# A change to a kernel

A Trainium2 kernel in raw Bass. Each change is traced through the code before it is run; then its result is given, and at the end why.

## The inputs

From the reference program:

~~~python
D_MODEL = 2048
BATCH = 1
SEQ = 256
DEPTH = 1
D_HGRN = D_MODEL // 2
HGRN_HEAD_DIM = 128
HGRN_HEADS = D_HGRN // HGRN_HEAD_DIM
D_CONV = D_MODEL - D_HGRN
D_MIX = D_HGRN + D_CONV
CONV_WIDTH = 3
CHUNK = 64
D_FF = -(-8 * D_MODEL // (3 * 256)) * 256
EPS = 1e-6
SPLIT_SIZES = (D_HGRN, D_HGRN, D_HGRN, D_HGRN, D_HGRN, D_CONV, D_CONV, D_CONV)
D_IN_PROJ = sum(SPLIT_SIZES)
SPLIT_OFFSETS = [int(o) for o in np.cumsum(SPLIT_SIZES)[:-1]]
N_HEADS_MLA = 8
Q_LORA_RANK = 512
KV_LORA_RANK = 512
QK_NOPE_DIM = 128
QK_ROPE_DIM = 64
QK_HEAD_DIM = QK_NOPE_DIM + QK_ROPE_DIM
V_HEAD_DIM = 128
MLA_WIDTH = N_HEADS_MLA * V_HEAD_DIM
N_HEADS_SB = 8
SB_HEAD_DIM = 128
SB_WIDTH = N_HEADS_SB * SB_HEAD_DIM
D_FF_2 = -(-8 * D_MODEL // (3 * 256)) * 256
D_IN = Q_LORA_RANK + KV_LORA_RANK + QK_ROPE_DIM + 3 * SB_WIDTH + 2 * D_MODEL
Q_BLOCK = 128
ROPE_THETA = 10000.0
_drawn_inputs = setup_inputs
def setup_inputs(seed=0):
    out = dict(first_inputs(seed))
    for name, value in second_inputs(seed + 1).items():
        if name != "x":
            out[name + "_2"] = value
    return out
def setup_inputs(seed=0):
    import zlib
    import numpy as np
    out = dict(_drawn_inputs(seed))
    spreads = {}
    factors = {'hgrn_norm_w': 6.934,
     'ffn_norm_w': 4.356,
     'final_norm_w': 2.677,
     'g_norm1_2': 7.138,
     'g_norm2_2': 4.209,
     'g_q_latent_2': 8.0,
     'g_kv_latent_2': 8.0,
     'g_q_head_2': 8.0,
     'g_k_head_2': 8.0}
    for name, (base, spread) in spreads.items():
        noise = np.random.default_rng([zlib.crc32(name.encode()), seed]).standard_normal(out[name].shape)
        drawn = base * np.exp(spread * noise) if base else spread * noise
        out[name] = __import__('jax').numpy.asarray(drawn.astype(out[name].dtype))
    for name, factor in factors.items():
        out[name] = (out[name] * factor).astype(out[name].dtype)
    return out
~~~

## The kernel

This version passes the check below. Parts that the changes do not touch are left out, as marked.

~~~python
from contextlib import ExitStack
import numpy as np
import concourse.bass as bass
from concourse import mybir
P = 128
S = 256
D = 2048
KT = D // P
EPS = 1e-6
BIG = -1.0e30
ALU = mybir.AluOpType
ACT = mybir.ActivationFunctionType
# ... lines 13 to 16 left out
RAW = 4
# ... lines 18 to 26 left out
KB = 1024
# ... lines 28 to 37 left out
class Tok:
# ... lines 39 to 43 left out
    def at(self):
        return self.queue.sem, self.queue.values[self.index]
class DmaTok:
# ... lines 47 to 51 left out
    def at(self):
        return self.sem, self.value
class Queue:
# ... lines 55 to 61 left out
    def do(self, fn, waits, cost=0.0, dma_sem=None):
        waits = list(waits) + self.held
# ... lines 64 to 78 left out
    def emit(self, eng):
        seen = {}
        for (fn, waits, dma_sem), counted in zip(self.ops, self.counted):
            for t in waits:
                sem, value = t.at()
# ... lines 84 to 94 left out
        self.t, self.r, self.free = t, r, []
# ... lines 96 to 98 left out
    def get(self, n=1):
        while len(self.items) < n:
            yield
        out = [self.items.pop(0) for _ in range(n)]
        return out[0] if n == 1 else out
    def put(self, slot, *toks):
        slot.free = list(toks)
# ... lines 106 to 110 left out
        self.tp = {}
# ... lines 112 to 115 left out
class Block:
    def __init__(self, tag, name, nb, groups, lhs, done, kts=None):
        self.tag, self.name, self.nb, self.groups = tag, name, nb, groups
        self.lhs, self.done = lhs, done
        self.kts = kts or [4 * g + i for g in groups for i in range(4)]
def two_block_kernel(nc, a, out, cut=None):
    ctx = ExitStack()
    with ctx:
# ... lines 124 to 128 left out
        def at(name, shape, dt, offset):
            assert offset + nbytes(shape) <= nc.sbuf_usable_end, (name, offset)
            return nc.alloc_sbuf_tensor_at(name, shape, dt, offset=offset)
# ... lines 132 to 135 left out
        def new(name, shape, dt=F32):
            return at(name, shape, dt, take(nbytes(shape)))
# ... lines 138 to 142 left out
        x = at("x", [P, 2, D], F32, x_at)
        hH = new("hH", [P, KT, S], F32R)
        hL = new("hL", [P, KT, S], F32R)
        ident = new("ident", [P, P])
# ... lines 147 to 154 left out
        adaF = new("adaF", [P, 96])
# ... lines 156 to 158 left out
        for i in range(NTMP):
            o = take(2 * KB)
            tmps.append(Slot(at(f"tmp{i}", [P, 512], F32, o), at(f"tmpr{i}", [P, 512], F32R, o)))
        tmp = Slots(tmps)
        ada_at = take(4 * KB)
        adacc = [at(f"adacc{i}", [P, 512], F32, ada_at + 2 * KB * i) for i in range(2)]
        arena = top[0]
        def ara(name, shape, dt=F32):
            return at(name, shape, dt, take(nbytes(shape)))
        mix_at = top[0]
        mH = ara("mH", [P, KT, S], F32R)
        mL = ara("mL", [P, KT, S], F32R)
        xT = at("xT", [P, KT, S], F32, mix_at)
        x0 = at("x0", [P, 2, D], F32, mix_at + 16 * KB)
        Qx = at("Qx", [P, 2, 1024], F32, x_at)
        Kx = at("Kx", [P, 2, 1024], F32, x_at + 8 * KB)
        qT = ara("qT", [P, 1024])
        TA = ara("TA", [P, 2048])
        TB = ara("TB", [P, 1024])
        ST = ara("ST", [P, 2, 4, P])
        sx_at = top[0]
        SX = ara("SX", [P, 2, 4, P])
        KC = at("KC", [P, 1024], F32, sx_at)
        Vv = ara("Vv", [P, 2, 512])
        Gg = ara("Gg", [P, 2, 512])
        U = ara("U", [P, 4, S + 2])
        msk = ara("msk", [P, 7, P], I32)
        top[0] = arena
        aH_at = top[0]
        aH = ara("aH", [P, 24, S], F32R)
        aL_at = top[0]
        aL = ara("aL", [P, 24, S], F32R)
        for t3, w, name in ((aH, whi, "xhi"), (aL, wlo, "xlo")):
            for i, kt in enumerate((20, 0, 4, 8)[:SPARE]):
                w.append(at(f"{name}{i}", [P, 2, 512], F32R, (aL_at if t3 is aL else aH_at) + kt * KB))
        fwB = ara("fwB", [P, D])
        gtB = ara("gtB", [P, D])
        top[0] = arena
        r1 = top[0]
        qn = ara("qn", [P, 8, S])
        kn = ara("kn", [P, 8, S])
        qr = ara("qr", [P, 8, S])
        kr = ara("kr", [P, 4, S])
        vm = ara("vm", [P, 2, 1024])
        yaH = at("yaH", [P, 8, S], F32R, r1)
        yaL = at("yaL", [P, 8, S], F32R, r1 + 8 * KB)
        ybH = at("ybH", [P, 8, S], F32R, r1 + 16 * KB)
        ybL = at("ybL", [P, 8, S], F32R, r1 + 24 * KB)
        ya_at = top[0]
        ya = ara("ya", [P, 8, S])
        r3 = top[0]
        qs = ara("qs", [P, 8, S])
        ks = ara("ks", [P, 8, S])
        vs = ara("vs", [P, 2, 1024])
        gl_at = [r1 + 32 * KB, ya_at, ya_at + 4 * KB] + [r3 + 4 * KB * i for i in range(5)]
        gl = [at(f"gl{i}", [P, 2, 512], F32, o) for i, o in enumerate(gl_at)]
        cqH = at("cqH", [P, 4, S], F32R, r3)
        cqL = at("cqL", [P, 4, S], F32R, r3 + 4 * KB)
        ckH = at("ckH", [P, 4, S], F32R, r3 + 8 * KB)
        ckL = at("ckL", [P, 4, S], F32R, r3 + 12 * KB)
        amask = at("amask", [P, 2, 384], F32, ada_at)
        banks = [ctx.enter_context(nc.psum_tensor(f"bank{i}", [P, 512], F32)) for i in range(8)]
        accs = [Acc([Slot(banks[2 * i]), Slot(banks[2 * i + 1])]) for i in range(2)]
        pst = Slots([Slot(b) for b in banks[4:]])
        PE = Queue(sem("s_pe"))
        AC = Queue(sem("s_act"))
        VE = Queue(sem("s_dve"))
        PO = Queue(sem("s_pool"))
        SP = Queue(sem("s_sp"))
        def mm(o, lhsT, rhs, start, stop, waits=()):
            n = int(np.prod(o.shape[1:]))
            cost = n / 2390.0 if lhsT.dtype == F32R else max(4 * n / 2390.0, 0.218)
            return PE.do(lambda e: e.matmul(o, lhsT, rhs, start=start, stop=stop), waits, cost)
        def tr(o, i, waits=(), n=P):
            return PE.do(lambda e: e.transpose(o, i, ident[0:n, 0:n]), waits, 0.109)
        def act(o, i, func, waits=(), bias=0.0, scale=1.0, accum=None, n=512):
            cost = 0.1 + n * 8.4e-4 + (0.15 if accum is not None else 0.0)
            if accum is None:
                return AC.do(lambda e: e.activation(o, i, func, bias=bias, scale=scale), waits, cost)
            return AC.do(lambda e: e.activation(o, i, func, bias=bias, scale=scale, accum_out=accum), waits, cost)
        def acopy(o, i, waits=(), n=512):
            return AC.do(lambda e: e.copy(o, i), waits, 0.1 + n * 8.4e-4)
        def tt(o, p, q, op, waits=(), n=512):
            return VE.do(lambda e: e.tensor_tensor(o, p, q, op), waits, 0.08 + n * 1.05e-3)
        def stt(o, p, s, q, op0, op1, waits=(), n=512):
            return VE.do(lambda e: e.scalar_tensor_tensor(o, p, s, q, op0, op1), waits, 0.08 + n * 1.05e-3)
        def ts(o, p, s1, s2, op0, op1=None, waits=(), n=512):
            if op1 is None:
                return VE.do(lambda e: e.tensor_scalar(o, p, s1, None, op0), waits, 0.08 + n * 8e-4)
            return VE.do(lambda e: e.tensor_scalar(o, p, s1, s2, op0, op1), waits, 0.08 + n * 8e-4)
        def red(o, i, op, waits=(), n=512):
            return VE.do(lambda e: e.tensor_reduce(o, i, AX_X, op), waits, 0.08 + n * 1.05e-3)
        def recip(o, i, waits=()):
            return VE.do(lambda e: e.reciprocal(o, i), waits, 0.1)
        def vset(o, value, waits=()):
            return VE.do(lambda e: e.memset(o, value), waits, 0.1)
        def ppow(o, i, p, waits=()):
            return PO.do(lambda e: e.tensor_tensor(o, i, p, ALU.pow), waits, 0.35 + 0.17 * int(o.shape[-1]))
        def load(queue, o, i, s, value, waits=()):
            queue.do(lambda e: e.dma_start(o, i), waits, dma_sem=s)
            return DmaTok(s, value)
        def fence():
            return [Tok(q, len(q.ops) - 1, q.clock) for q in (PE, AC, VE, PO) if q.ops]
        def join(toks):
            for q in (PE, AC, VE, PO, SP):
# ... lines 264 to 297 left out
        VECS = load(AC, vec[:, :], a["vec"], sem("s_vec"), 16)
        s_late = sem("s_late")
        LATE = DmaTok(s_late, 64)
        s_ident = sem("s_ident")
        CONST = DmaTok(s_ident, 16)
        def load_late():
            load(SP, msk[:, :, :].rearrange("p a b -> p (a b)"), a["msk"], s_late, 0)
            load(SP, grope[:, :, :].rearrange("p a b -> p (a b)"), a["grope"].partition_broadcast(P), s_late, 0)
            load(SP, posi[:, :], a["pos"], s_late, 0)
            load(SP, freq[:, :], a["freq"].partition_broadcast(P), s_late, 0)
# ... lines 308 to 315 left out
        def sc(b, n=1):
            return stat[:, b:b + n]
# ... lines 318 to 321 left out
        def rsqrt(o, i, n, div, waits):
            t = ts(sc(i, n), sc(i, n), 1.0 / div, EPS, ALU.mult, ALU.add, waits, n=n)
# ... lines 324 to 326 left out
        def small_vectors():
# ... lines 328 to 333 left out
            T_LB.append(ts(sc(b_om, 16), sc(b_lb, 16), -1.0, 1.0, ALU.mult, ALU.add, [t], n=16))
# ... lines 335 to 339 left out
        after_unit = {}
        def issue():
            while len(unit_tok) < len(unit_src):
# ... lines 343 to 350 left out
                if u == 0:
                    for i in range(2):
                        sl = slice(512 * i, 512 * i + 512)
                        FIRST.append(load(SP, dst[:, sl], a[name][k][:, sl], sem(f"s_first{i}"), 16))
                    load_xT(1)
                    unit_tok.append(load(SP, dst[:, 1024:2048], a[name][k][:, 1024:2048], s_raw[0], 16))
                    load_xT(2)
                    continue
                unit_tok.append(load(SP, dst, a[name][k], s_raw[u % RAW], 16 * (u // RAW + 1), w))
                if u in after_unit:
                    after_unit[u]()
# ... lines 362 to 367 left out
        def ada_unit(j, g, u):
# ... lines 369 to 375 left out
            for k in range(4):
                src, ccol = raw[u % RAW][:, k, :], sc(b_c + 4 * g + k)
                if t is None:
                    t = ts(slot.t[:, :], src, ccol, None, ALU.mult, None, [unit_tok[u]] + T_C + slot.free)
                else:
                    t = stt(slot.t[:, :], src, ccol, slot.t[:, :], ALU.mult, ALU.add, [unit_tok[u], t])
# ... lines 382 to 387 left out
        def ada_sum(j, slot, t):
# ... lines 389 to 398 left out
            t1 = tt(v4(lo.t), v4(b.t), ident[:, :].unsqueeze(1).to_broadcast([P, 4, P]), ALU.mult, [tp, CONST])
            pst.put(b, t1)
            o = adaF[:, 4 * j:4 * j + 4]
            t2 = red(o, v4(lo.t), ALU.add, [t1])
            tmp.put(lo, t2)
            ada_ready[j] = tt(o, o, vc("b_ada", 4 * j, 4), ALU.add, [t2], n=4)
        def transposed(pieces, waits):
            yield from ripe(*waits)
            b = yield from pst.get()
            for k, src in enumerate(pieces):
                t = tr(b.t[:, P * k:P * k + P], src, list(waits) + [CONST] + b.free)
            return b, t
        def split_scaled(pieces, waits, n=S):
            for oh, _, src, scale in pieces:
                ta = act(oh, src, ACT.Copy, waits, scale=scale, n=n)
            for oh, ol, src, scale in pieces:
                t = stt(ol, src, scale, f(oh), ALU.mult, ALU.subtract, [ta], n=n)
            return t
        def split(oh, ol, src, waits, n=512):
            ta = acopy(oh, src, waits, n=n)
            return tt(ol, src, f(oh), ALU.subtract, [ta], n=n)
        def lhs_of(hi, lo, toks):
            return lambda kt, m: (hi[:, kt, :], lo[:, kt, :], toks.get((kt, m), toks.get(kt)))
# ... lines 422 to 425 left out
        XT_AT = (0, 2, 4, 8, 12, 16)
# ... lines 427 to 429 left out
        def load_xT(i):
            sl = slice(XT_AT[i], XT_AT[i + 1])
            t = load(SP, xT[:, sl, :], a["xT"][:, sl, :], s_x[i], 16)
            for kt in range(XT_AT[i], XT_AT[i + 1]):
                xT_tok[kt] = t
        X0 = []
        def load_x0(m):
            X0.append(load(SP, x0[:, m, :], a["x"][:, m, :], s_x0[m], 16))
        def stat_x0():
# ... lines 439 to 446 left out
            t = red(sc(b_r1, 2), sc(ssq, 8).rearrange("p (a b) -> p a b", a=2), ALU.add, [t], n=8)
            R1.append(rsqrt(b_r1, b_r1, 2, D, [t]))
        def prep_h1(k0, n=4):
            for kt in range(k0, k0 + n):
                h1Tok[kt] = split_scaled([(hH[:, kt, :], hL[:, kt, :], xT[:, kt, :], vc("attn_norm_w", kt))],
                                         [xT_tok[kt], VECS])
# ... lines 453 to 455 left out
        def evac_mix(kind, g):
            def go(acc, tp):
# ... lines 458 to 467 left out
                if kind in ("i", "gate"):
                    for m in range(2):
                        r = sc(b_r1 + m)
                        if kind == "i":
                            t = act(Vv[:, m, :], cs[m].t[:, :], ACT.Copy, w, scale=r)
                        else:
                            t = act(Gg[:, m, :], cs[m].t[:, :], ACT.Sigmoid, w, scale=r)
# ... lines 475 to 480 left out
                for m in range(2):
                    r, s = sc(b_r1 + m), ss[m]
                    if kind == "q":
                        t = act(s.t[:, :], cs[m].t[:, :], ACT.Sigmoid, [tp, R1[0]] + s.free, scale=r)
                        t = stt(s.t[:, :], cs[m].t[:, :], r, s.t[:, :], ALU.mult, ALU.mult, [t])
                    else:
                        t = act(s.t[:, :], cs[m].t[:, :], ACT.Copy, [tp, R1[0]] + s.free, scale=r)
                    acc.done(m, t)
                    toks.append(t)
                src, toks = toks, []
                for m in range(2):
                    b, t = yield from transposed([ss[m].t[:, P * k:P * k + P] for k in range(4)], [src[m]])
# ... lines 493 to 497 left out
                    elif kind in ("ff", "fb"):
                        z = int(kind == "ff")
                        act(tok_half(TA[:, 1024 * z:1024 * z + 1024], m), bv, ACT.Sigmoid, [t] + again)
                        t = act(tok_half(Kx[:, 1 - z, :], m), bv, ACT.Sigmoid, [], scale=-1.0)
# ... lines 502 to 506 left out
                    else:
# ... lines 508 to 512 left out
                        ty = split(mH[:, k:k + 4, P * m:P * m + P], mL[:, k:k + 4, P * m:P * m + P], v4(ys.t), [t])
                        tmp.put(ys, ty)
                        toks.append(ty)
                    pst.put(b, t)
                    toks.append(t)
                if kind in ("ff", "fb"):
                    z = int(kind == "ff")
                    yield
                    for hd in range(4):
                        col = (0 if z else 8) + 4 * g + hd
                        sl = slice(S * hd, S * hd + S)
                        o, k = TA[:, 1024 * z:1024 * z + 1024][:, sl], Kx[:, 1 - z, sl]
                        ts(o, o, sc(b_om + col), sc(b_lb + col), ALU.mult, ALU.add, [toks[-1]] + T_LB, n=S)
                        t = ts(k, k, sc(b_om + col), None, ALU.mult, None, [], n=S)
# ... lines 527 to 529 left out
                if kind == "b":
                    for kt in range(8 + 4 * g, 12 + 4 * g):
                        mixTok[kt] = toks[-2]
                G[kind] = toks
            return go
        def conv(g, toks):
            G = grp[g]
            G["y"] = {}
            for m in range(2):
                s = yield from tmp.get()
                ws = []
                for i in range(4):
                    kt = 4 * g + i
                    o = s.t[:, P * i:P * i + P]
                    sh = [U[:, i, P * m + d:P * m + d + P] for d in range(3)]
                    t = ts(o, sh[0], vc("conv_w", kt), None, ALU.mult, None, toks + T_U + s.free, n=P)
                    t = stt(o, sh[1], vc("conv_w", 8 + kt), o, ALU.mult, ALU.add, [t], n=P)
                    t = stt(o, sh[2], vc("conv_w", 16 + kt), o, ALU.mult, ALU.add, [t], n=P)
# ... lines 548 to 557 left out
        def hgrn(g):
# ... lines 559 to 569 left out
            upd.append(tt(KC[:, :], Kx[:, 0, :], Kx[:, 1, :], ALU.add, w + (G0["sx_free"] if g else []), n=1024))
# ... lines 571 to 636 left out
            if g == 1:
                X1.append(load(SP, x[:, :, :], a["x"], s_x1, 16, G["x_free"]))
# ... lines 639 to 646 left out
            for m in range(2):
                b = bs[m]
                for hd in range(4):
                    sl = slice(P * hd, P * hd + P)
                    mm(b.t[:, sl], ST[:, m, hd, :], Vv[:, m, sl], True, False,
                       [scores[0], scores[1]] + sx + G["i"] + b.free)
                    tp = mm(b.t[:, sl], SX[:, 1 - m, hd, :], Vv[:, 1 - m, sl], False, True)
                yield
                t = act(ss[m].t[:, :], b.t[:, :], ACT.Square, [tp] + ss[m].free)
                outs.append(red(sc(b_o + 4 * m, 4), v4(ss[m].t), ALU.add, [t]))
# ... lines 657 to 665 left out
            for p2 in range(2):
# ... lines 667 to 669 left out
                k0 = 4 * g + 2 * p2
                t = split_scaled([(mH[:, k0 + i, :], mL[:, k0 + i, :], b.t[:, S * i:S * i + S],
                                   vc("hgrn_norm_w", k0 + i)) for i in range(2)], [tp])
                pst.put(b, t)
                mixTok[k0] = mixTok[k0 + 1] = t
# ... lines 675 to 680 left out
        def resid1(j):
            def go(acc, tp):
                while not X1:
                    yield
                sl = slice(512 * j, 512 * j + 512)
                tv, ta = [], []
                for m in range(2):
                    c = acc.slots[m].t
                    tv.append(tt(x[:, m, sl], x[:, m, sl], c[:, :], ALU.add, [tp] + X1))
                    ta.append(act(c[:, :], x[:, m, sl], ACT.Square, [tv[m]], accum=sc(ssq + 4 * m + j)))
                    acc.done(m, ta[m])
                x_tok[j] = tv
                if j == 3:
                    t = red(sc(b_r2, 2), sc(ssq, 8).rearrange("p (a b) -> p a b", a=2), ALU.add, ta, n=8)
                    R2.append(rsqrt(b_r2, b_r2, 2, D, [t]))
                for p2 in range(2):
                    k0 = 4 * j + 2 * p2
                    b, tp = yield from transposed([x[:, m, P * kt:P * kt + P] for kt in (k0, k0 + 1)
# ... lines 699 to 701 left out
                    t = split_scaled([(hH[:, k0 + i, :], hL[:, k0 + i, :], b.t[:, S * i:S * i + S],
                                       vc("ffn_norm_w", k0 + i)) for i in range(2)], [tp])
                    pst.put(b, t)
                    h2Tok[k0] = h2Tok[k0 + 1] = t
            return go
        PARTS = ((0, 6), (6, 11))
        def ffn_blocks(tag, w_gu, w_dn, lhs, factor, first, last):
            blocks = []
            for part, (f0, f1) in enumerate(PARTS):
                toks, gates = {}, {}
                def gate(j, gates=gates):
                    def go(acc, tp):
# ... lines 714 to 717 left out
                        for m in range(2):
# ... lines 719 to 722 left out
                            else:
                                r = sc(b_r2 + m)
                                t = act(s.t[:, :], c[:, :], ACT.Sigmoid, [tp, factor[0]] + s.free, scale=r)
# ... lines 726 to 729 left out
                def up(j, gates=gates, toks=toks, f0=f0):
                    def go(acc, tp):
# ... lines 732 to 742 left out
                        k0 = 4 * (j - f0)
                        for m in range(2):
# ... lines 745 to 748 left out
                            sl = slice(P * m, P * m + P)
                            t = split(aH[:, k0:k0 + 4, sl], aL[:, k0:k0 + 4, sl], v4(b.t), [t])
                            pst.put(b, t)
                        for k in range(4):
                            toks[k0 + k] = t
                    return go
                for j in range(f0, f1):
                    blocks.append(Block(f"{tag}.gate{j}", w_gu, j, range(4), lhs, gate(j)))
                    blocks.append(Block(f"{tag}.up{j}", w_gu, 11 + j, range(4), lhs, up(j)))
                for j in range(4):
                    blocks.append(Block(f"{tag}.down{part}.{j}", w_dn, j, range(f0, f1), lhs_of(aH, aL, toks),
                                        (first, last)[part](j), list(range(4 * (f1 - f0)))))
            return blocks
        def add_x(j):
            def go(acc, tp):
                sl = slice(512 * j, 512 * j + 512)
                x_tok[j] = []
                for m in range(2):
                    t = tt(x[:, m, sl], x[:, m, sl], acc.slots[m].t[:, :], ALU.add, [tp])
# ... lines 768 to 778 left out
        def load_fw():
            FW.append(load(SP, fwB[:, :], a["final_norm_w"].partition_broadcast(P), s_fw, 16, fence()))
        def fin1(j):
            def go(acc, tp):
                sl = slice(512 * j, 512 * j + 512)
                tr3 = []
                for m in range(2):
# ... lines 786 to 788 left out
                    c, o = acc.slots[m].t, x[:, m, sl]
                    t = tt(s.t[:, :], o, c[:, :], ALU.add, [acc.tp[m]] + s.free)
                    ta = act(c[:, :], s.t[:, :], ACT.Square, [t], accum=sc(b_ss + 8 * m + j))
                    tv = tt(o, s.t[:, :], fwB[:, sl], ALU.mult, [t] + FW)
# ... lines 793 to 802 left out
                    t = red(sc(b_mm + 2 * m, 2), sc(b_ss + 8 * m, 8).rearrange("p (a b) -> p a b", a=2), ALU.add,
                            [tb], n=8)
                    t1 = ts(sc(b_r34 + m), S0, EPS / D, EPS * EPS, ALU.mult, ALU.add, [t], n=1)
                    t1 = stt(sc(b_r34 + m), S1, 1.0 / D, sc(b_r34 + m), ALU.mult, ALU.add, [t1], n=1)
                    t1 = ppow(sc(b_r34 + m), sc(b_r34 + m), sc(b_half), [t1, T_HALF])
                    t = ts(sc(b_r3 + m), S0, 1.0 / D, EPS, ALU.mult, ALU.add, [t], n=1)
                    tr3.append(ppow(sc(b_r3 + m), sc(b_r3 + m), sc(b_half), [t]))
                    if m == 0:
                        while not all(i in ada_ready for i in range(8)):
                            yield
                        tA = stt(sc(b_A1, 16), adaF[:, 16:32], 1.0, vc("g_norm1", 0, 16), ALU.add, ALU.mult,
                                 [ada_ready[i] for i in range(8)], n=16)
                        H = spread(b_r34, b_A1, 0, tA, h3Tok)
# ... lines 816 to 820 left out
                for i in range(4):
                    for m in range(2):
                        o = x[:, m, 512 * i:512 * i + 512]
                        X2.append(act(o, o, ACT.Copy, tr3 + H.state["rest"], scale=sc(b_r3 + m)))
                    yield
            return go
        class spread:
            def __init__(self, b_r, b_A, sh, tA, toks):
                self.b_r, self.b_A, self.sh, self.tA, self.toks = b_r, b_A, sh, tA, toks
                self.state = {}
                self.read = []
            def __call__(self, m, tr_):
                spawn(self.first(m, tr_), True)
            def scaled(self, s, m, j, tr_, by_act):
                o = x[:, m, 512 * j:512 * j + 512]
                if by_act:
                    t = act(s.t[:, :], o, ACT.Copy, [tr_] + s.free, scale=sc(self.b_r + m))
                else:
# ... lines 839 to 853 stand in the diff
                t2 = tt(lo, z, f(hi), ALU.subtract, [t1], n=2 * n)
                pst.put(b, t)
                tmp.put(aux, t2)
                for i in range(2):
                    for m in ms:
                        self.toks[k0 + i, m] = t2
                return tp
            def first(self, m, tr_):
                while m and 0 not in self.state:
                    yield
                ss = yield from tmp.get(2)
# ... lines 865 to 871 stand in the diff
                    while m == 0 and p >= FIRST_PIECES - 1 and (p >= FIRST_PIECES) + 1 > self.state.get("next", 0):
                        yield
                self.state[m] = tr_
                if m == 1:
                    spawn(self.rest(), True)
            def rest(self):
                while 0 not in self.state:
                    yield
                for j in range(2, 4):
                    ss = yield from tmp.get(2)
                    ty = [self.scaled(ss[m], m, j, self.state[m], m == 0) for m in range(2)]
                    for p in range(2):
                        tp = yield from self.piece(4 * j + 2 * p, (0, 1),
                                                   [ss[m].t[:, S * p + P * i:S * p + P * i + P] for i in range(2)
                                                    for m in range(2)], ty)
                        yield
                    for s in ss:
                        tmp.put(s, tp)
                self.state["rest"] = self.read
        ROPE = []
        def rope_tables():
# ... lines 893 to 903 left out
            for i, quarter in enumerate((0.0, 0.0, 0.25, 0.25)):
                z = slice(32 * i, 32 * i + 32)
                A, K = ang.t[:, z], k.t[:, z]
                t0 = ts(A, freq[:, :], sc(pf + i % 2), None, ALU.mult, None, [t, LATE] + ang.free + k.free, n=32)
                u = ts(K, A, float(1 / (2 * np.pi)), quarter, ALU.mult, ALU.add, [t0], n=32)
                u = ts(K, K, magic, None, ALU.add, None, [u], n=32)
                u = ts(K, K, -magic, -quarter, ALU.add, ALU.add, [u], n=32)
                for cc in (c1, c2, c3):
                    u = stt(A, K, -cc, A, ALU.mult, ALU.add, [u], n=32)
                us.append(ts(A, A, lim, -lim, ALU.min, ALU.max, [u], n=32))
# ... lines 914 to 919 left out
            for i, dst in enumerate((sind, cosd)):
                t = ts(dst[:, :, 0:32], dst[:, :, 32:64], (-1.0, 1.0)[i], None, ALU.mult, None, [u], n=64)
            ROPE.append(t)
        def rotate(o, src, aux, m, heads, waits):
            def bc(t):
                return t[:, m, :].unsqueeze(1).to_broadcast([P, heads, 64])
            def part(ap, i):
# ... lines 927 to 929 left out
            for i in range(2):
                sn = sind[:, m, 32 * i:32 * i + 32].unsqueeze(1).to_broadcast([P, heads, 32])
                ws.append(tt(part(aux, i), part(src, 1 - i), sn, ALU.mult, waits + ROPE, n=n // 2))
            t = tt(o, src, bc(cosd), ALU.mult, ws + waits, n=n)
            return tt(o, o, aux, ALU.add, ws + [t], n=n)
        cqTok, ckTok = {}, {}
        M = {}
        def latent(hi, lo, gname, toks):
            def go(acc, tp):
                ss = yield from tmp.get(2)
                b_i, b_r = cols(2), cols(2)
                src = []
# ... lines 942 to 948 left out
                for m in range(2):
                    src.append(act(ss[m].t[:, :], ss[m].t[:, :], ACT.Copy, [t], scale=sc(b_r + m)))
                for p2 in range(2):
                    b, tp = yield from transposed([ss[m].t[:, P * k:P * k + P] for k in (2 * p2, 2 * p2 + 1)
                                                   for m in range(2)], src)
                    yield
                    k0 = 2 * p2
                    t = split_scaled([(hi[:, k0 + i, :], lo[:, k0 + i, :], b.t[:, S * i:S * i + S],
                                       vc(gname, k0 + i)) for i in range(2)], [tp])
                    pst.put(b, t)
                    toks[k0] = toks[k0 + 1] = t
# ... lines 960 to 963 left out
        def evac_kpe(acc, tp):
# ... lines 965 to 977 left out
            src = s1.t[:, 0:P].rearrange("p (a b) -> p a b", a=2)
            t = tt(src, b.t[:, 0:P].rearrange("p (a b) -> p a b", a=2),
# ... lines 980 to 984 left out
            for m in range(2):
                ws.append(rotate(kpe[:, m:m + 1, :], src[:, m:m + 1, :],
# ... lines 987 to 991 left out
        def evac_qrope(acc, tp):
# ... lines 993 to 1001 left out
            for m in range(2):
                s, o = ss[m], ss[2 + m]
                t = act(o.t[:, :], s.t[:, :], ACT.Square, [tc[m]] + o.free)
                tss = red(sc(b_qss + 8 * m, 8), v8(o.t), ALU.add, [t])
# ... lines 1006 to 1008 left out
                aux = yield from tmp.get()
                t = rotate(v8(o.t), v8(s.t), v8(aux.t), m, 8, [t, tss] + aux.free)
                tmp.put(aux, t)
# ... lines 1012 to 1015 left out
        def evac_nope(which, n):
# ... lines 1017 to 1019 left out
            def go(acc, tp):
# ... lines 1021 to 1027 left out
                aux = yield from tmp.get()
                t = None
                for m in range(2):
                    t = act(aux.t[:, :], ss[m].t[:, :], ACT.Square, [tc[m]] + ([t] if t else aux.free))
                    t = red(sc(b_i + 4 * m, 4), v4(aux.t), ALU.add, [t])
                    tr_.append(t)
                    yield
                tmp.put(aux, t)
                src = []
                for m in range(2):
                    o = sc(b_i + 4 * m, 4)
                    if which == "q":
                        while "qrot" not in M:
                            yield
                        t = tt(o, o, sc(b_qss + 8 * m + 4 * n, 4), ALU.add, [tr_[m]] + M["qrot"][m][1], n=4)
                    else:
                        while "kpe" not in M:
                            yield
                        t = ts(o, o, sc(b_kss + m), None, ALU.add, None, [tr_[m]] + M["kpe"], n=4)
# ... lines 1047 to 1050 left out
                    src.append(t)
                    yield
                for m in range(2):
                    b, tp = yield from transposed([ss[m].t[:, P * k:P * k + P] for k in range(4)], [src[m]])
                    tmp.put(ss[m], tp)
                    yield
                    t = act(dst[:, 4 * n:4 * n + 4, P * m:P * m + P], v4(b.t), ACT.Copy, [tp], scale=gcol)
# ... lines 1058 to 1062 left out
        def rope_heads(which):
# ... lines 1064 to 1066 left out
            for m in range(2):
# ... lines 1068 to 1078 left out
                sl = slice(P * m, P * m + P)
                if which == "q":
                    o = qr[:, :, sl].rearrange("p (a two) t -> p a two t", two=2)
                    acopy(o[0:64, :, 0, :], v4(b.t)[0:64], [tp] + M["qr0"])
                    t = acopy(o[64:128, :, 1, :], v4(b.t)[64:128], [])
                else:
                    t = acopy(kr[:, :, sl], v4(b.t), [tp])
# ... lines 1086 to 1088 left out
        def evac_plain(dst, n, key):
            def go(acc, tp):
                for m in range(2):
                    t = acopy(dst[:, m, 512 * n:512 * n + 512], acc.slots[m].t[:, :], [tp])
                    acc.done(m, t)
                M[key, n] = [t]
                return
                yield
            return go
# ... lines 1098 to 1101 left out
        def values(tail, s, v, h, waits, n_slots):
# ... lines 1103 to 1108 left out
            sl = slice(P * h, P * h + P)
            mm(b.t[:, 0:S], v[:, 0, sl], s.t[:, 0:S], True, False, [t] + M[n_slots, h // 4] + b.free)
            tp = mm(b.t[:, P:S], v[:, 1, sl], s.t[:, S:384], False, True)
# ... lines 1112 to 1114 left out
        def mla_head(h):
# ... lines 1116 to 1127 left out
            t = stt(s.t[:, 0:384], b.t[:, 0:384], float(192.0 ** -0.5), amask[:, 0, :], ALU.mult, ALU.add,
# ... lines 1129 to 1132 left out
            t = ts(sc(mx, 2), sc(mx, 2), -1.0, None, ALU.mult, None, [t], n=2)
            yield
            act(s.t[:, 0:P], s.t[:, 0:P], ACT.Exp, [t], bias=sc(mx), accum=sc(sm), n=P)
            t = act(s.t[:, P:384], s.t[:, P:384], ACT.Exp, [], bias=sc(mx + 1), accum=sc(sm + 1), n=S)
            t = recip(sc(rc, 2), sc(sm, 2), [t])
            t1 = ts(s.t[:, 0:P], s.t[:, 0:P], sc(rc), None, ALU.mult, None, [t], n=P)
            t = ts(s.t[:, P:384], s.t[:, P:384], sc(rc + 1), None, ALU.mult, None, [t], n=S)
# ... lines 1140 to 1147 left out
        def ya_split():
# ... lines 1149 to 1151 left out
            for i in range(4):
                sl = slice(2 * i, 2 * i + 2)
                t = split(yaH[:, sl, :], yaL[:, sl, :], ya[:, sl, :], w + [y_tok["a", 2 * i + 1]])
# ... lines 1155 to 1158 left out
        def evac_heads(dst, n, key):
            def go(acc, tp):
                ss = yield from tmp.get(2)
                src = []
                for m in range(2):
                    t = acopy(ss[m].t[:, :], acc.slots[m].t[:, :], [tp] + ss[m].free)
                    acc.done(m, t)
                    src.append(t)
                for m in range(2):
                    b, tp = yield from transposed([ss[m].t[:, P * k:P * k + P] for k in range(4)], [src[m]])
# ... lines 1169 to 1174 left out
        def sb_head(h):
            n = h // 4
            while not (("qs", n) in M and ("ks", n) in M and ("vs", n) in M and "r1_free" in M):
# ... lines 1178 to 1184 left out
            t = stt(s.t[:, 0:384], b.t[:, 0:384], float(128.0 ** -0.5), amask[:, 1, :], ALU.mult, ALU.add,
                    [t] + s.free + AM, n=384)
            pst.put(b, t)
            tl = act(l.t[:, 0:384], s.t[:, 0:384], ACT.Sigmoid, [t] + l.free, scale=-1.0, n=384)
# ... lines 1189 to 1206 left out
            yield from values(tail, s, vs, h, [t], "vs")
        glTok = {}
        def evac_gl(i):
            def go(acc, tp):
# ... lines 1211 to 1225 left out
                for m in range(2):
                    t = acopy(gl[i][:, m, :], acc.slots[m].t[:, :], [tp] + w)
# ... lines 1228 to 1230 left out
        def gl_sigmoid():
            for i in range(8):
                while i not in glTok or len(sb_done) < 8:
                    yield
                o = gl[i][:, :, :].rearrange("p a b -> p (a b)")
# ... lines 1236 to 1240 left out
        def evac_mla(j):
            def go(acc, tp):
# ... lines 1243 to 1246 left out
                for m in range(2):
                    t = tt(ss[m].t[:, :], acc.slots[m].t[:, :], gl[j][:, m, :], ALU.mult,
# ... lines 1249 to 1252 left out
        def evac_sb(j):
            def go(acc, tp):
# ... lines 1255 to 1257 left out
                for m in range(2):
                    s, t = merge[j][m]
                    g = gl[4 + j][:, m, :]
                    t1 = tt(g, acc.slots[m].t[:, :], g, ALU.mult, [tp, glSig[j + 4]])
                    acc.done(m, t1)
                    tv.append(tt(s.t[:, :], s.t[:, :], g, ALU.add, [t, t1]))
                for m in range(2):
# ... lines 1265 to 1269 left out
                    sl = slice(P * m, P * m + P)
                    t = split(hH[:, 4 * j:4 * j + 4, sl], hL[:, 4 * j:4 * j + 4, sl], v4(b.t), [t])
# ... lines 1272 to 1279 left out
        def gate_tiles(part):
            for j in range(4):
                q = 4 * part + j
# ... lines 1283 to 1285 left out
                t = tt(v4(s.t), ident[:, :].unsqueeze(1).to_broadcast([P, 4, P]),
                       adaF[:, 4 * q:4 * q + 4].unsqueeze(2).to_broadcast([P, 4, P]), ALU.mult,
# ... lines 1288 to 1295 left out
                GT[part, j] = t
        h4Tok = {}
        b_r5 = cols(2)
        def gated_add(part, j, then=None):
            def go(acc, tp):
                while (part, j) not in GT:
                    yield
                sl = slice(512 * j, 512 * j + 512)
                for m in range(2):
# ... lines 1305 to 1307 left out
                    c, o = acc.slots[m].t, x[:, m, sl]
                    tc = tt(s.t[:, :], c[:, :], gtB[:, sl], ALU.mult, [acc.tp[m], GT[part, j]] + s.free)
                    t = tt(o, o, s.t[:, :], ALU.add, [tc] + X2)
                    tmp.put(s, t)
                    if part == 2:
# ... lines 1313 to 1324 left out
        def norm4(j, m, t):
            if j < 3:
                return
            t = red(sc(b_r5 + m), sc(b_ss + 8 * m, 4), ALU.add, [t], n=4)
            t = rsqrt(b_r5 + m, b_r5 + m, 1, D, [t])
            if m == 0:
                tA = stt(sc(b_A2, 16), adaF[:, 64:80], 1.0, vc("g_norm2", 0, 16), ALU.add, ALU.mult,
                         [ada_ready[i] for i in range(12, 20)], n=16)
                H2.append(spread(b_r5, b_A2, 48, tA, h4Tok))
# ... lines 1334 to 1336 left out
            H2[0](m, t)
        s_out = sem("s_out")
        n_out = [0]
        def store(j, m, t):
            sl = slice(512 * j, 512 * j + 512)
            load(SP, out[:, m, sl], x[:, m, sl], s_out, 0, [t])
            n_out[0] += 1
        blocks = []
        lhs1 = lhs_of(hH, hL, h1Tok)
        IN_AT = {"q": 0, "ff": 2, "fb": 4, "i": 6, "gate": 8, "b": 10, "c": 12, "h": 14}
        for g in range(2):
            for kind in ("q", "ff", "fb", "i", "gate", "c", "h", "b"):
                blocks.append(Block(f"in.{kind}{g}", "w_in", IN_AT[kind] + g, range(4), lhs1, evac_mix(kind, g)))
        lhsm = lhs_of(mH, mL, mixTok)
        for j in range(4):
            blocks.append(Block(f"out.{j}", "w_out", j, (0, 2, 1, 3), lhsm, resid1(j)))
        blocks += ffn_blocks("ffn", "w_gu", "w_down", lhs_of(hH, hL, h2Tok), R2, add_x, fin1)
        lhs3 = lhs_of(hH, hL, h3Tok)
# ... lines 1355 to 1364 stand in the diff
            blocks.append(Block(f"uv.{n}", "w_ukv", 2 + n, (0,), lck, evac_plain(vm, n, "vm")))
# ... lines 1366 to 1373 stand in the diff
        for j in range(4):
            blocks.append(Block(f"mla.{j}", "w_mla", j, range(2), lya, evac_mla(j)))
            blocks.append(Block(f"sb.{j}", "w_sb", j, range(2), lyb, evac_sb(j)))
        lme = lhs_of(hH, hL, meTok)
        for j in range(4):
            blocks.append(Block(f"out2.{j}", "w_out2", j, range(4), lme, gated_add(2, j, norm4)))
        blocks += ffn_blocks("ffn2", "w_gu2", "w_down2", lhs_of(hH, hL, h4Tok), None,
                             lambda j: gated_add(5, j), lambda j: gated_add(5, j, store))
        if cut:
            blocks = blocks[:1 + [b.tag for b in blocks].index(cut[0])]
        chunks = []
        ada_at_unit = {}
        ada_todo = [(j, g) for j in range(24) for g in range(4)]
        since = -4
# ... lines 1388 to 1393 stand in the diff
                halves = 1 if blk.name == "w_kpe" else 2
# ... lines 1395 to 1401 stand in the diff
                    ada_todo.pop(0)
                    since = 0
        if not cut:
            assert not ada_todo
        lo_t, pe_t = {}, {}
        buf, spare, freed = {}, {}, {}
        def split_chunk(c):
            blk, ci, u, hf = chunks[c]
            ensure(lambda: u < len(unit_tok), f"unit {u}")
            if c in spare:
                i, t = spare[c]
                w = [pe_t[t]]
            else:
                i = ring.pop(0)
                w = freed.get(i, [])
            buf[c] = i
            if c == 0:
                pieces = [(k, k + 1, FIRST[k]) for k in range(2)]
# ... lines 1420 to 1422 left out
            for k0, k1, t in pieces:
                src = raw[u % RAW][:, 2 * hf + k0:2 * hf + k1, :]
                n = 512 * (k1 - k0)
                th = acopy(whi[i][:, k0:k1, :], src, [t] + w, n=n)
                tl = tt(wlo[i][:, k0:k1, :], src, f(whi[i][:, k0:k1, :]), ALU.subtract, [th, t] + w, n=n)
                lo_t[c] += [tl] * (k1 - k0)
                if c == 0:
                    prep_h1(k0 + 1, 1)
            if hf == 1 or blk.name == "w_kpe":
# ... lines 1432 to 1440 left out
        def pe_visit(c, ms):
            blk, ci, u, hf = chunks[c]
            acc = accs[blocks.index(blk) % 2]
            if ci == 0 and ms[0] == 0:
                ensure(lambda: acc.ready, f"accumulators for {blk.tag}")
# ... lines 1446 to 1448 left out
            if blk.name == "w_kpe":
# ... lines 1450 to 1452 left out
                for kt in range(KT):
                    xh, xl, tok = blk.lhs(kt, 1)
                    mm(o, wh[:, kt, :], xh, kt == 0, False, [lo_t[c][0], tok] + acc.slots[0].free)
                    mm(o, wl[:, kt, :], xh, False, False)
                    t = mm(o, wh[:, kt, :], xl, False, kt == KT - 1)
                done_with(c, t)
                spawn(blk.done(acc, t), True)
                return
            for i in range(2):
                k = 2 * ci + i
                kt = blk.kts[k]
                for m in ms:
                    ensure(lambda: blk.lhs(kt, m)[2] is not None, f"{blk.tag} row tile {kt}")
                if i and len(ms) == 1:
                    run_tasks()
                for m in ms:
                    xh, xl, tok = blk.lhs(kt, m)
                    o, sl = acc.slots[m].t[:, :], slice(P * m, P * m + P)
                    mm(o, xh[:, sl], wh[:, i, :], k == 0, False, [lo_t[c][i], tok] + (acc.slots[m].free if k == 0 else []))
                    mm(o, xh[:, sl], wl[:, i, :], False, False)
                    t = mm(o, xl[:, sl], wh[:, i, :], False, k == len(blk.kts) - 1)
                    if k == len(blk.kts) - 1:
                        acc.tp[m] = t
            if ms[-1] == 1:
                done_with(c, t)
            if k == len(blk.kts) - 1 and ms[0] == 0:
                spawn(blk.done(acc, t), True)
        def start_of(tag):
            for c, (blk, ci, u, hf) in enumerate(chunks):
                if blk.tag == tag and ci == 0:
# ... lines 1483 to 1491 left out
        when("ffn.gate0", lambda: F0.append(fence()), 4)
        when("ffn.gate0", lambda: join(F0[0]), 8)
        when("ffn.gate1", load_fw)
        when("ffn.gate8", lambda: spawn(rope_tables()))
# ... lines 1496 to 1498 left out
        def attention_memory():
            w = fence()
            M["qr0"] = [PO.do(lambda e: e.memset(qr[:, :, :], 0.0), w)]
            AM.append(load(SP, amask[:, :, :].rearrange("p a b -> p (a b)"), a["amask"], s_am, 16, w))
            M["att0"] = w
        when("c_q", attention_memory, SKEW)
        when("c_q", lambda: join(M["att0"]), SKEW + 2)
        for h in range(8):
            when("uq.0", lambda h=h: spawn(mla_head(h)))
        when("uq.0", lambda: spawn(ya_split()))
        for h in range(8):
            when("ks.0", lambda h=h: spawn(sb_head(h)))
        when("gl.0", lambda: spawn(gl_sigmoid()))
        when("ffn2.gate0", lambda: F1.append(fence()), 4)
        when("ffn2.gate0", lambda: join(F1[0]), 8)
        when("in.q0", small_vectors, 4)
        when("in.q0", lambda: spawn(stat_x0(), True), 8)
# ... lines 1516 to 1524 stand in the diff
        starts = [n for n in (start_of("c_q"), start_of("ffn2.gate0")) if n > 0]
        early = {}
        for n in starts:
            for i, after in enumerate((n - 11, n - 9, n - 7, n - 5)[:SPARE]):
                spare[n + i] = HL + i, after
                early[n - SKEW - AHEAD + i] = n + i
        for n in starts + [len(chunks) + 1000]:
            while c < min(n - SKEW, len(chunks)):
                visits.append((c, (0, 1), [c + AHEAD, early.get(c, c + AHEAD)]))
                c += 1
            if c < len(chunks):
                for i in range(SKEW):
                    visits.append((c + i, (0,), [n - 1, early.get(c + i, n - 1)]))
                for i in range(SKEW):
                    visits.append((c + i, (1,), []))
                for i in range(SKEW):
                    visits.append((n + i, (0,), []))
# ... lines 1542 to 1548 left out
        for c, ms, ds in visits:
# ... lines 1550 to 1554 left out
            pe_visit(c, ms)
            if ms[-1] == 1:
# ... lines 1557 to 1566 left out
        for q in (PE, AC, VE, PO, SP):
            q.count()
        with nc.Block() as block:
# ... lines 1570 to 1582 left out
            def _(e):
                SP.emit(e)
                e.wait_ge(s_out, 16 * n_out[0])
NBLOCKS = {"w_in": 16, "w_out": 4, "w_gu": 22, "w_down": 4, "w_ada": 24, "w_in2a": 2, "w_in2b": 14, "w_kpe": 1,
# ... lines 1587 to 1603 left out
def layout(inputs):
# ... lines 1605 to 1625 left out
    amask = np.concatenate([np.where(t[None, :] <= t[:, None], 0, BIG), none,
# ... lines 1627 to 1630 left out
    return {
# ... lines 1632 to 1637 left out
        "ident": np.eye(P, dtype=np.float32),
        "msk": msk,
        "amask": amask,
# ... lines 1641 to 1648 left out
        "w_in2b": units(w2[:, 1088:]),
# ... lines 1650 to 1657 left out
~~~

## The check

Each version is built for the chip and then run in the instruction-level simulator with its race detector on. The run must end, and the outputs must be finite and agree with the reference within bounds. A version can fail by a data race, a semaphore race, a deadlock, NaN or inf, wrong values, a read of memory that it has not written, or a refusal by the build. The simulator fills memory that was never written with NaN and refuses most reads of bytes that still belong to an earlier tile.

## Change 1, to the kernel above

~~~diff
--- before.py
+++ after.py
@@ -839,15 +839,19 @@
                     t = ts(s.t[:, :], o, sc(self.b_r + m), None, ALU.mult, None, [tr_] + s.free)
                 self.read.append(t)
                 return t
-            def piece(self, k0, ms, src, waits):
+            def piece(self, k0, ms, src, waits, by_act=True):
                 b, tp = yield from transposed(src, waits)
                 aux = yield from tmp.get()
                 n = P * len(ms)
                 tl = slice(P * ms[0], P * ms[0] + n)
                 for i in range(2):
                     kt, sl = k0 + i, slice(n * i, n * i + n)
-                    t = act(aux.t[:, sl], b.t[:, sl], ACT.Identity, [tp, self.tA] + aux.free,
-                            bias=adaF[:, self.sh + kt:self.sh + kt + 1], scale=sc(self.b_A + kt), n=n + 100)
+                    shift, w = adaF[:, self.sh + kt:self.sh + kt + 1], [tp, self.tA] + aux.free
+                    if by_act:
+                        t = act(aux.t[:, sl], b.t[:, sl], ACT.Identity, w, bias=shift, scale=sc(self.b_A + kt),
+                                n=n + 100)
+                    else:
+                        t = ts(aux.t[:, sl], b.t[:, sl], sc(self.b_A + kt), shift, ALU.mult, ALU.add, w, n=n)
                 z = aux.t[:, 0:2 * n].rearrange("p (a b) -> p a b", a=2)
                 hi, lo = hH[:, k0:k0 + 2, tl], hL[:, k0:k0 + 2, tl]
                 t1 = VE.do(lambda e: e.tensor_copy(hi, z), [t], 0.08 + 2 * n * 5.2e-4)
@@ -865,7 +869,8 @@
                 ty = [self.scaled(ss[0], m, 0, tr_, False), self.scaled(ss[1], m, 1, tr_, True)]
                 for p in range(4):
                     y, o = ss[p // 2], S * (p % 2)
-                    tp = yield from self.piece(2 * p, (m,), [y.t[:, o:o + P], y.t[:, o + P:o + S]], [ty[p // 2]])
+                    tp = yield from self.piece(2 * p, (m,), [y.t[:, o:o + P], y.t[:, o + P:o + S]], [ty[p // 2]],
+                                               p != 2 if m == 0 else p % 2 == 0)
                     if p % 2:
                         tmp.put(y, tp)
                     self.state["first", m] = p
@@ -1355,10 +1360,13 @@
         blocks.append(Block("c_q", "w_in2a", 0, range(4), lhs3, latent(cqH, cqL, "g_q_latent", cqTok)))
         blocks.append(Block("c_kv", "w_in2a", 1, range(4), lhs3, latent(ckH, ckL, "g_kv_latent", ckTok)))
         blocks.append(Block("k_pe", "w_kpe", 0, (0,), lhs3, evac_kpe, list(range(KT))))
+        vs_blocks = [Block(f"vs.{n}", "w_in2b", 4 + n, range(4), lhs3, evac_plain(vs, n, "vs")) for n in range(2)]
+        blocks.append(vs_blocks[0])
         lcq, lck = lhs_of(cqH, cqL, cqTok), lhs_of(ckH, ckL, ckTok)
         blocks.append(Block("uq.rope", "w_uq", 0, (0,), lcq, evac_qrope))
         for n in range(2):
             blocks.append(Block(f"uq.{n}", "w_uq", 1 + n, (0,), lcq, evac_nope("q", n)))
+        blocks.append(vs_blocks[1])
         for n in range(2):
             blocks.append(Block(f"uk.{n}", "w_ukv", n, (0,), lck, evac_nope("k", n)))
         for n in range(2):
@@ -1366,8 +1374,6 @@
         for i, (dst, key) in enumerate(((qs, "qs"), (ks, "ks"))):
             for n in range(2):
                 blocks.append(Block(f"{key}.{n}", "w_in2b", 2 * i + n, range(4), lhs3, evac_heads(dst, n, key)))
-        for n in range(2):
-            blocks.append(Block(f"vs.{n}", "w_in2b", 4 + n, range(4), lhs3, evac_plain(vs, n, "vs")))
         for i in range(8):
             blocks.append(Block(f"gl.{i}", "w_in2b", 6 + i, range(4), lhs3, evac_gl(i)))
         lya, lyb = lhs_of(yaH, yaL, yaTok), lhs_of(ybH, ybL, ybTok)
@@ -1388,6 +1394,8 @@
         for bi, blk in enumerate(blocks):
             ng = a[blk.name].shape[0] // NBLOCKS[blk.name]
             part = blk.tag.split(".")[0]
+            if blk.tag in ("gl.0", "ffn2.gate0"):
+                since = -4
             for gi, g in enumerate(blk.groups):
                 u = len(unit_src)
                 unit_src.append((blk.name, blk.nb * ng + g))
@@ -1395,7 +1403,9 @@
                 for hf in range(halves):
                     chunks.append((blk, 2 * gi + hf, u, hf))
                 since += 1
-                every = {"in": 5, "out": 4, "ffn": 2, "ffn2": 3}.get(part)
+                every = {"in": 5, "out": 4, "ffn": 2, "gl": 4, "ffn2": 3}.get(part)
+                if blk.tag in ("ffn.down1.2", "ffn.down1.3"):
+                    every = None
                 if every and since >= every and ada_todo and (ada_todo[0][0] < 20 or part == "ffn2"):
                     ada_at_unit[u] = (len(unit_src),) + ada_todo[0]
                     unit_src.append(("w_ada", 4 * ada_todo[0][0] + ada_todo[0][1]))
@@ -1516,9 +1526,8 @@
         load_xT(0)
         after_unit[1] = lambda: load_xT(3)
         after_unit[2] = lambda: load_xT(4)
-        after_unit[4] = lambda: load(SP, ident[:, :], a["ident"], s_ident, 16)
-        after_unit[5] = lambda: load_x0(0)
-        after_unit[7] = lambda: load_x0(1)
+        after_unit[4] = lambda: load_x0(0)
+        after_unit[6] = lambda: (load_x0(1), load(SP, ident[:, :], a["ident"], s_ident, 16))
         after_unit[9] = load_late
         issue()
         visits, c = [], 0
~~~

### Trace

1. Hunks in order.
   - `piece` gains `by_act`. With False, the scale-and-shift from PSUM bank `b.t` into `aux.t` runs as `ts` on VE instead of `act` on AC.
   - `first` passes `p != 2` for m=0 and `p % 2 == 0` for m=1.
   - `vs.0` moves to just after `k_pe`, and `vs.1` to just after `uq.1`. Their old place after `ks` is removed.
   - `since` is reset to -4 at `gl.0` and `ffn2.gate0`.
   - `every` gains `"gl": 4` and becomes None for `ffn.down1.2` and `ffn.down1.3`, so `w_ada` units move.
   - `x0` loads move to units 4 and 6, and `ident` moves from unit 4 to unit 6.

2. The new `ts`. Its operands are `b.t[:, sl]` (one PSUM tensor input), `sc(self.b_A + kt)` and `adaF[:, c:c+1]`, both [P,1] fp32 scalars, with output `aux.t` in SBUF. One PSUM tensor input is legal on VectorE, as is a pair of pointer scalars of one dtype. It computes in*A + shift, the same formula as `Identity` with scale and bias. The waits are `[tp, self.tA] + aux.free`. The following `tensor_copy(hi, z)` waits on `[t]`, where t is the second `ts` on the in-order queue. `pst.put(b, t)` releases the bank on that token. For p=0..3, m=0 gives act, act, ts, act and m=1 gives act, ts, act, ts; within one piece both i trips use one engine, so a single t covers both. Are the `adaF` shifts ready? In `fin1`, `tA` waits for `ada_ready` 0..7, which covers columns 0..31; in `norm4` it waits for 12..19, which covers columns 48..79. Closed.

3. Late binding: `ts` receives its arguments by call, so its lambda holds its own `o, p, s1, s2`. Closed.

4. `vs` moved earlier. `vs` lies at r3+16..24 KB. `cqH..ckL` take r3..r3+16 KB, so they are disjoint. Its writer is `acopy` in `evac_plain`, after `join(M["att0"])` at `c_q` + SKEW + 2. `sb_head` polls `("vs", n) in M`, and `values` waits on that token. Its lhs is `lhs3`, still live because `ks` and `gl` read it later. The `gl[6]` and `gl[7]` tiles overlap `vs`; the waits of `evac_gl` are left out, but those blocks are still later. Nothing printed fails.

5. `ident` moved. It is the sole load on `s_ident`, value 16, and `CONST` is awaited in `transposed` and `ada_sum`. The `x0` tile is at `mix_at + 16 KB`, past the 16 KB of `xT`. Units 4 and 6 precede any `w_ada` unit, which first follows the ninth group. Closed.

6. Ada schedule, counted. Need: 96 units, of which 80 (j < 20) may go before ffn2.
   - `in`: 64 groups, since starts at -4. Emits fall after groups 9, 14, ..., 64, which is 12.
   - `out`: 16 groups, every 4: 4. Total 16.
   - `ffn` before the change: 48 + 24 + 40 + 20 = 132 groups, every 2, up to 66 emits. 16 + 66 = 82, so all 80 were emitted by the end of ffn.
   - `ffn` after: `down1.2` and `down1.3` (5 + 5 groups) are excluded, leaving 122 groups and 61 emits. Total 77.
   - 77 = 19*4 + 1. So j=0..18 are complete, and j=19 has only g=0.
   - `gl`: since -4, emits after groups 8, 12 and 16, giving (19,1), (19,2), (19,3). Total 80.
   - `ffn2`: since -4, every 3, emits after 7, 10, ..., 52; 16 emits, total 96. The `not ada_todo` assertion holds. The last lands within the groups of `ffn2.down0.0` (49..54), and `gated_add(5, j)` polls `GT`. Closed for ffn2.

7. Are j 0..7 ready for `fin1`? They finish at emit 32, inside ffn. Yes.

8. What holds the partial sum of j=19 between `ffn.down1.1` and `gl.1`? `ada_unit` runs `ts(slot.t, src, ccol, ...)` for the first piece only and `stt(slot.t, src, ccol, slot.t, mult, add, [unit_tok[u], t])` for the rest, with `ccol = sc(b_c + 4*g + k)`. The sum over 16 row tiles therefore spans g=0..3 in one slot. The line choosing the slot is left out. The only accumulators printed are `adacc0` and `adacc1`, at `ada_at` and `ada_at + 2 KB`, and no other printed line uses them.

9. Who else owns those bytes? `amask = at("amask", [P, 2, 384], F32, ada_at)` takes 3072 bytes per partition from `ada_at`. It covers all of `adacc0` and the first 1024 bytes of `adacc1`. `attention_memory`, at `c_q` + SKEW, does `load(SP, amask..., s_am, 16, w)` with `w = fence()`. Before the change no ada unit fell between `c_q` and ffn2, so the overlay was sound. Now g=0 of j=19 is in an accumulator when that load overwrites it, and g=1..3 continue on the mask bytes.

10. Is this caught as a race? The load waits on a fence that includes the VE write of g=0. VE awaits `AM` in the `stt` of the heads. The load looks ordered against ada's write of g=0 and the heads' mask reads, so the damage is likely in the data.

11. Which values? With the j-parity slot, `adacc1` elements 0..255 hold `amask[:, 1, 128:384]`. The layout is [tri | none | tri], so elements 128..255 hold the triangular part with `BIG = -1.0e30`. With the other slot, BIG is present as well, from `amask[:, 0, :]`. `ada_sum` reduces over partitions, so entries reach about -1e30 to -1e32, still finite in fp32.

12. Follow on. j=19 gives `adaF[:, 76:80]`, within `adaF[:, 64:80]`, read by `norm4` as `tA = (adaF + 1) * g_norm2`. The h4 features of such a row tile become about 1e30 and above. The `ffn2` gate and up products are then about 1e30 each, and the gate times sigmoid times up exceeds 3.4e38, so it becomes inf. `split` then computes inf - inf = NaN, which reaches `aH/aL` and the output.

13. A second effect: any `sb_head` whose mask `stt` follows those ada updates reads a mask altered by ada sums. `gl_sigmoid` waits for `len(sb_done) < 8` to end, so heads may still be running during `gl`. That gives wrong values too, but depends on interleaving.

14. Weighing. The overwrite of the j=19 partial sum happens on every schedule; the altered mask is only possible. The one unseen link is the slot choice. Forecast: the build goes through and no race is reported, then the modulation scale carries mask constants and ffn2 overflows to inf and NaN. Finite wrong values are the next possibility.

Verdict before the run: it produces NaN or inf (chance of passing: 6 in 100).

### Result

The version read memory that it had not written, or went out of bounds.

~~~text
RuntimeError: Attempt to read data for sbuf tensor adacc1_91 (id: 48) accessed memory that's potentially conflicting with
  - amask_145 (line 131, 
~~~

## Trying a fix

Steps 8 and 9 found this overlay: the message's `adacc1_91` holds the open sum of j=19, and `amask_145` is the mask loaded over it. The message is cut after `line 131`. The mask needs bytes of its own, because the `gl` updates also run beside live heads.

~~~diff
--- before.py
+++ after.py
@@ -217,5 +217,5 @@
         ckH = at("ckH", [P, 4, S], F32R, r3 + 8 * KB)
         ckL = at("ckL", [P, 4, S], F32R, r3 + 12 * KB)
-        amask = at("amask", [P, 2, 384], F32, ada_at)
+        amask = ara("amask", [P, 2, 384])
         banks = [ctx.enter_context(nc.psum_tensor(f"bank{i}", [P, 512], F32)) for i in range(8)]
         accs = [Acc([Slot(banks[2 * i]), Slot(banks[2 * i + 1])]) for i in range(2)]
~~~

The attention tiles end 68 KB into the arena, so the mask takes 68 to 71 KB. The first layout already reaches about 71.5 KB with `msk`, so space suffices. Only `U` and `msk` lay there, both dead by `c_q`, and the load waits on the fence. The accumulators stay untouched through `gl`. What remains is a slot shortage or missing wait in left-out lines, now that `ada_sum` for j=19 runs beside the heads; a pass is likely. Chance of passing: 84 in 100.

The patched version passed the check.

The run confirms that separate bytes for `amask` are enough for the check; the patched version was not run on a chip. It cures the fault, adds no order and keeps the whole change. It gives up the sharing of 3 KB with the accumulators. The schedule is another place to mend: by the counts of step 6, leaving `every` at 2 for `ffn.down1.2` and `ffn.down1.3` would put all 80 units before `c_q` again, but would take back that part of the change. "also run beside live heads" is too firm: the printed code allows it, but left-out lines set the timing. "The accumulators stay untouched through `gl`" is true only of the mask load: the updates of j=19 still write there.

## Why change 1 failed

The rule comes from the check: most reads of bytes that belong to another tile are refused. Bytes may be lent to another tensor only while they hold nothing that is still to be read, such as an unfinished sum. The overlay stood in the passing kernel under the protection of the schedule, together with the fence before the mask load: its 82 places let every sum with j below 20 finish before `c_q`, and the rest started in `ffn2`. By the code a chip would be harmed too: the DMA overwrites a live partial sum.

The trace in hindsight. The cause was found; the predicted ending was not. Steps 6, 8 and 9 decide the case, and their counts hold. Step 14, "no race is reported, then the modulation scale carries mask constants and ffn2 overflows", is false as to what comes first: the run stopped at the refused read. The values of steps 11 and 12 were never reached, and step 11 rests on left-out mask lines.

Step 4, "The `gl[6]` and `gl[7]` tiles overlap `vs`", is false: `gl[6]` is at r3 + 12 KB, inside `ks`; only `gl[7]`, at r3 + 16 KB, overlaps `vs`.

The message settles the slot doubt of step 8 for this sum: the slot is `adacc1`, as a choice by the parity of j would give; the line that chooses it is left out. The patched version also rules out the altered mask of step 13, because the accumulators and the mask no longer share bytes.

To carry over. When a change moves units of a multi-part accumulation to later blocks, count which sum is left half done or not yet read at each point where its accumulator's bytes are lent to another tensor, and remember that this check refuses most such reads before any wrong value spreads.
